# A change to a kernel

A Trainium2 kernel in raw Bass. Each change is traced through the code before it is run; then its result is given, and at the end why.

## The inputs

From the reference program:

~~~python
D_MODEL = 1024
BATCH = 1
SEQ = 1024
DEPTH = 2
DEC_BATCH = 8
DEC_SEQ = 1
PAST_LEN = 2048
PAGE_SIZE = 128
N_AB = (DEPTH + 1) // 2
N_C = DEPTH // 2
D_A = D_MODEL // 2
DK_A = 128
H_A = D_A // DK_A
DV_A = D_A // H_A
CHUNK_A = 64
D_B = D_MODEL // 2
HD_B = 64
H_B = D_B // HD_B
N_KV_B = 2
REP_B = H_B // N_KV_B
CMP_BLOCK = 32
CMP_STRIDE = 16
CMP_HIDDEN = 2 * HD_B
SEL_BLOCK = 64
N_SEL = 16
N_LOCAL = 2
WINDOW = 512
WIN_BLOCK = 128
QB_SEL = 64
D_C = D_MODEL
CHUNK_C = 128
G_C = 8
GC_DIM = D_C // G_C
D_FF = 4 * D_MODEL
A_COLS = 4 * D_A
KV_COLS = 2 * N_KV_B * HD_B
B_COLS = D_B + 3 * KV_COLS + 3 * H_B
AB_COLS = A_COLS + B_COLS
ATT_SCALE = HD_B ** -0.5
EPS = 1e-6
BIG = 1e6
kernel_name = "hgrn2_nsa_gmlp_hybrid_step"
_drawn_inputs = setup_inputs
def setup_inputs(seed: int = 0) -> dict:
    key = jax.random.key(seed)
    ks = jax.random.split(key, 32)
    nrm = lambda k, shape, scale: jax.random.normal(k, shape, jnp.float32) * scale
    n_pages = PAST_LEN // PAGE_SIZE
    n_pool = (DEC_BATCH * n_pages * 5) // 4
    w_buf = min(WINDOW, PAST_LEN)
    page_table = jax.random.permutation(ks[0], n_pool)[:DEC_BATCH * n_pages].reshape(DEC_BATCH, n_pages).astype(jnp.int32)
    return {
        "x_prompt": nrm(ks[1], (BATCH, SEQ, D_MODEL), 1.0),
        "x_sample": nrm(ks[2], (DEC_BATCH, DEC_SEQ, D_MODEL), 1.0),
        "cache_cmp_kv": nrm(ks[3], (N_AB, n_pool, PAGE_SIZE, 2, N_KV_B, HD_B), 1.0),
        "cache_sel_kv": nrm(ks[4], (N_AB, n_pool, PAGE_SIZE, 2, N_KV_B, HD_B), 1.0),
        "state_win_kv": nrm(ks[5], (N_AB, DEC_BATCH, w_buf, 2, N_KV_B, HD_B), 1.0),
        "state_hgrn": nrm(ks[6], (N_AB, DEC_BATCH, H_A, DK_A, DV_A), 0.5),
        "page_table": page_table,
        "norm_mix": 1.0 + nrm(ks[7], (DEPTH, D_MODEL), 0.1),
        "norm_ffn": 1.0 + nrm(ks[8], (DEPTH, D_MODEL), 0.1),
        "norm_final": 1.0 + nrm(ks[9], (D_MODEL,), 0.1),
        "w_in_ab": nrm(ks[10], (N_AB, D_MODEL, AB_COLS), D_MODEL ** -0.5),
        "w_out_ab": nrm(ks[11], (N_AB, D_A + D_B, D_MODEL), (D_A + D_B) ** -0.5),
        "hgrn_lower_bounds": nrm(ks[12], (N_AB, D_A), 0.5),
        "hgrn_norm": 1.0 + nrm(ks[13], (N_AB, DV_A), 0.1),
        "cmp_pe": nrm(ks[14], (N_AB, 2, CMP_BLOCK, HD_B), 0.1),
        "cmp_w1": nrm(ks[15], (N_AB, 2, CMP_BLOCK * HD_B, CMP_HIDDEN), (CMP_BLOCK * HD_B) ** -0.5),
        "cmp_w2": nrm(ks[16], (N_AB, 2, CMP_HIDDEN, HD_B), CMP_HIDDEN ** -0.5),
        "w_in_c": nrm(ks[17], (N_C, D_MODEL, 2 * D_C), D_MODEL ** -0.5),
        "ln_c_g": 1.0 + nrm(ks[18], (N_C, D_C), 0.1),
        "ln_c_b": nrm(ks[19], (N_C, D_C), 0.1),
        "w_s": nrm(ks[20], (N_C, G_C, CHUNK_C, CHUNK_C), CHUNK_C ** -0.5),
        "b_s": 1.0 + nrm(ks[21], (N_C, G_C, CHUNK_C), 0.1),
        "w_out_c": nrm(ks[22], (N_C, D_C, D_MODEL), D_C ** -0.5),
        "w_ffn1": nrm(ks[23], (DEPTH, D_MODEL, D_FF), D_MODEL ** -0.5),
        "w_ffn2": nrm(ks[24], (DEPTH, D_FF, D_MODEL), D_FF ** -0.5),
    }
def setup_inputs(seed=0):
    import zlib
    import numpy as np
    out = dict(_drawn_inputs(seed))
    spreads = {}
    factors = {}
    for name, (base, spread) in spreads.items():
        noise = np.random.default_rng([zlib.crc32(name.encode()), seed]).standard_normal(out[name].shape)
        drawn = base * np.exp(spread * noise) if base else spread * noise
        out[name] = __import__('jax').numpy.asarray(drawn.astype(out[name].dtype))
    for name, factor in factors.items():
        out[name] = (out[name] * factor).astype(out[name].dtype)
    return out
~~~

## The kernel

This version passes the check below. Parts that the changes do not touch are left out, as marked.

~~~python
from contextlib import ExitStack
import concourse.bass as bass
from concourse import mybir
F32 = mybir.dt.float32
F32R = mybir.dt.float32r
BF16 = mybir.dt.bfloat16
I32 = mybir.dt.int32
U8 = mybir.dt.uint8
ALU = mybir.AluOpType
ACT = mybir.ActivationFunctionType
AX = mybir.AxisListType
P = 128
D = 1024
SEQ = 1024
NB = 8
T = SEQ + NB
TC = T // 3
KT = D // P
NT = SEQ // P
NH = 4
HB = 8
PAST = 2048
WIN = 512
NCMP_P = 63
# ... lines 25 to 28 left out
NBASE = 0
UNIT = 1024
def build(nc, x_prompt, x_sample, cache_cmp, cache_sel, state_win, state_hgrn, page_table,
# ... lines 32 to 36 left out
    with ctx:
        A = KT * T * 4
        base = (nc.sbuf_base + 31) // 32 * 32
        R_H = base
        R_X = R_H + A
        R_W = R_X + 2 * A
        R_G = R_W + 2 * 4 * UNIT + 4 * 8 * UNIT
        R_C = R_G + 2 * A
        def at(name, off, shape, dt=F32):
            return nc.alloc_sbuf_tensor_at(name, shape, dt, offset=off)
        cpos = [R_C]
        def const(name, shape, dt=F32):
# ... lines 49 to 56 left out
        def sem(name):
            return ctx.enter_context(nc.semaphore(name))
        psum = ctx.enter_context(nc.psum_tensor("psum", [P, 8, 512], F32))
        def pset(s):
            return psum[:, 3 * s:3 * s + 3, 0:TC]
        def thirds(ap):
            return ap.rearrange("p (c t) -> p c t", c=3)
        ident = const("ident", [P, P])
# ... lines 65 to 72 left out
        epsc = const("epsc", [P, 1])
        zeroc = const("zeroc", [P, 1])
        hT = at("hT", R_H, [P, KT, T])
        xhi = at("xhi", R_X, [P, KT, T], F32R)
        xlo = at("xlo", R_X + A, [P, KT, T], F32R)
# ... lines 78 to 92 left out
        ws_raw = at("ws_raw", R_H + 8192, [P, 8, P])
        wsT = at("wsT", R_H + 12288, [P, 8, P])
        bsb = at("bsb", R_H + 16384, [P, 8, P])
        vCs = at("vCs", R_H + 20480, [NB, D])
        ws00 = at("ws00", R_H + 24576, [NB, 8])
        i8w = at("i8w", R_H + 24608, [NB, 8, NB])
        vstat = at("vstat", R_H + 24864, [P, 9, 2, 6])
        vagg = at("vagg", R_H + 25760, [P, 9, 4])
# ... lines 101 to 108 left out
        s_h0 = sem("residual_started")
        w_landed = [sem("w_landed0"), sem("w_landed1")]
        w_hi = sem("w_hi")
        w_ready = sem("w_ready")
        unit_done = sem("unit_done")
# ... lines 114 to 120 left out
        n_lo = sem("norm_lo")
        s_spill = sem("spilled")
# ... lines 123 to 127 left out
        def link(eng, ins):
            s, k = (dve_c, "dve") if eng == "dve" else (act_c, "act")
            chain[k] += 1
            ins.then_inc(s, 1)
            return s, chain[k]
# ... lines 133 to 136 left out
        phases = {}
# ... lines 138 to 144 left out
        def wcols(w, c0, width):
            return w.rearrange("(k p) n -> p k n", p=P)[:, :, c0:c0 + width]
        def sp_units(sp, first, sources, rows=8):
            for j, src in enumerate(sources):
                u = first + j
                if u >= 2:
                    sp.wait_ge(w_ready, u - 1)
                sp.dma_start(wraw[:, u % 2, :].rearrange("p (k n) -> p k n", k=rows), src)\
                    .then_inc(w_landed[u % 2], 16)
        def sp_ffn(sp, layer, first):
            w1 = w_ffn1[layer].rearrange("(k p) n -> p k n", p=P)
            w2 = w_ffn2[layer].rearrange("(k p) n -> p k n", p=P)
            with sp.Fori(0, FFG) as g:
                for j in range(8):
# ... lines 159 to 164 left out
                    slot = (first + j) % 2
# ... lines 166 to 172 left out
        def pool_split(pool, first, count):
            def unit(u, o):
                s, r = u % 4, u % 2
                pool.wait_ge(w_landed[r], o * 8 + 16 * (u // 2 + 1))
                if u >= 4:
                    pool.wait_ge(unit_done, o + (u - 3))
                elif not isinstance(o, int):
                    pool.wait_ge(unit_done, o)
                raw = wraw[:, r, :]
                pool.tensor_tensor(whl[:, s, 0, :], raw, zeroc[:, 0:1].to_broadcast([P, UNIT]),
                                   ALU.add).then_inc(w_hi, 1)
                pool.wait_ge(w_hi, o + (u + 1))
                pool.tensor_tensor(whl[:, s, 1, :], raw, whl[:, s, 0, :].bitcast(F32),
                                   ALU.subtract).then_inc(w_ready, 1)
            start = first
            if first < 4:
                for u in range(first, first + 4):
                    unit(u, 0)
                start += 4
            n = (first + count - start) // 4
            if n:
                with pool.Fori(0, n) as i:
                    for j in range(4):
                        unit(start + j, i * 4)
# ... lines 197 to 204 stand in the diff
                        last = pe.matmul(psum[:, 3 * bset + c, 0:TC], w,
                                         rhs[ah][:, k0 + k, c * TC:(c + 1) * TC],
                                         start=(k == 0 and n == 0), stop=(k == kn - 1 and n == 2))
            last.then_inc(inc, 1)
        def n_product(pe, slot, bank, tile, inc, n_inc):
            lo, m = tile * P, (P if tile < NT else NB)
# ... lines 211 to 240 left out
        def dve_norm(dve, n, final=False):
            gain = gains[:, n, :]
            n -= NBASE
            dve.wait_ge(n_std, n + 1)
            dve.reciprocal(nrs[:, :], nrs[:, :]).then_inc(n_rs, 1)
            dve.wait_ge(n_rs, n + 1)
            def y(k):
                if final and k >= 2:
                    dve.wait_ge(y_T, k - 1)
                dve.scalar_tensor_tensor(ntmp[:, k % 2, :], hT[:, k, :], gain[:, k:k + 1],
                                         nrs[:, :], ALU.mult, ALU.mult).then_inc(n_y, 1)
            if final:
                for k in range(KT):
                    y(k)
                return
            y(0)
            for k in range(KT):
                if k + 1 < KT:
                    if k >= 1:
                        dve.wait_ge(n_lo, 8 * n + k)
                    y(k + 1)
                dve.wait_ge(n_hi, 8 * n + k + 1)
                dve.tensor_tensor(xlo[:, k, :], ntmp[:, k % 2, :], xhi[:, k, :].bitcast(F32),
                                  ALU.subtract).then_inc(n_lo, 1)
# ... lines 265 to 268 left out
        f_res = sem("mlp_residual")
# ... lines 270 to 276 stand in the diff
                    if j < 2:
# ... lines 278 to 284 stand in the diff
                        pe.wait_ge(w_ready, g * 8 + (first + 4 + n // 2 + 1))
# ... lines 286 to 318 left out
        c_in = sem("gmlp_small_landed")
        c_tril = sem("gmlp_tril")
        c_wT = sem("gmlp_ws_transposed")
        c_wev = sem("gmlp_ws_ready")
        c_v = sem("gmlp_v_gelu")
        c_vn = sem("gmlp_v_normed")
        c_st = sem("gmlp_stats")
        c_sd = sem("gmlp_std")
        c_u = sem("gmlp_u_gelu")
# ... lines 328 to 330 left out
        c_lo = sem("gmlp_lo")
        c_res = sem("gmlp_residual")
        c_i8 = sem("gmlp_i8w")
        def sp_gmlp(sp):
# ... lines 335 to 340 left out
            sp.dma_start(bsb[:, :, :].rearrange("p g t -> p (g t)"),
                         b_s[0:1].rearrange("a g t -> a (g t)").to_broadcast([P, 8 * P]))\
                .then_inc(c_in, 16)
            with nc.allow_non_contiguous_dma(reason="eight numbers"):
                sp.dma_start(ws00[:, :], w_s[0, :, 0, 0:1].rearrange("g a -> a g").to_broadcast([NB, 8]))\
                    .then_inc(c_in, 16)
        def pool_gmlp(pool):
            pool.wait_ge(c_in, 16 * 5)
            pool.affine_select(out=ws_raw[:, :, :], in_=ws_raw[:, :, :], compare_op=ALU.is_ge, fill=0.0,
# ... lines 350 to 360 stand in the diff
                pe.wait_ge(w_ready, u + 2)
                for t in range(NT + 1):
                    n = pair * 9 + t
                    if n >= 6:
                        pe.wait_ge(c_v, n - 5)
# ... lines 366 to 371 stand in the diff
                    pe.wait_ge(c_v, 36)
                else:
                    pe.wait_ge(c_u, k - 1)
                t_product(pe, u % 4, k % 2, (xhi, xlo), 0, KT, P, 0, unit_done)
            pe.wait_ge(c_vn, 9)
            pe.wait_ge(c_wev, 1)
            pe.wait_ge(c_i8, 8)
            for g in range(8):
                s = 3 * (g % 2)
                if g < 2:
                    pe.wait_ge(c_u, 7 + g)
                else:
                    pe.wait_ge(c_y, g - 1)
                for c in range(NT):
                    pe.matmul(psum[:, s + c // 4, (c % 4) * P:(c % 4 + 1) * P],
# ... lines 387 to 393 stand in the diff
                if n < 2:
# ... lines 395 to 401 stand in the diff
                for t in range(NT + 1):
                    n = pair * 9 + t
                    cols = slice(256 * pair, 256 * pair + 256)
                    if t < NT:
                        act.wait_ge(part_done, part_cv + 8 * pair + t + 1)
                        act.activation(vC[:, t, cols], psum[:, n % 6, 0:256], ACT.Gelu_apprx_tanh)\
                            .then_inc(c_v, 1)
                    else:
                        act.wait_ge(unit_done, u + 2)
                        act.wait_ge(s_spill, 16 * SPILLS)
                        act.activation(vCs[:, cols], psum[0:NB, n % 6, 0:256], ACT.Gelu_apprx_tanh)\
                            .then_inc(c_v, 1)
# ... lines 414 to 431 stand in the diff
                m = P if t < NT else NB
                src = vC[:, t, :] if t < NT else vCs[:, :]
                dve.wait_ge(c_v, 27 + t + 1)
                for h in range(2):
                    s, v = link("dve", dve.bn_stats(vstat[0:m, t, h, :], src[:, 512 * h:512 * h + 512]))
# ... lines 437 to 442 stand in the diff
                m = P if t < NT else NB
                src = vC[:, t, :] if t < NT else vCs[:, :]
                s, v = link("dve", dve.tensor_scalar(src, src, vagg[0:m, t, 0:1], vagg[0:m, t, 3:4],
                                                     ALU.subtract, ALU.mult))
                dve.wait_ge(s, v)
# ... lines 448 to 453 stand in the diff
                for h in range(2):
                    s, v = link("dve", dve.tensor_tensor(
# ... lines 456 to 481 left out
        vHs = at("vHs", R_H + 16384, [NB, 512])
# ... lines 483 to 488 stand in the diff
        kvs = nc.dram_tensor("kv_scratch", [T, 768], F32, kind="Internal").ap()
        hX = at("hX", R_X, [P, 2, NH * SEQ])
        hatt = at("hatt", R_X + 32768, [P, NT, NH, P])
        bT = at("bT", R_X + 49536, [P, NH, T])
# ... lines 493 to 495 left out
        hsq = at("hsq", R_X + H, [P, 2, T])
        hrs = at("hrs", R_X + H + 8 * T, [P, 2, T])
# ... lines 498 to 504 stand in the diff
        a_st = sem("kv_stored")
# ... lines 506 to 508 left out
        a_g = sem("gates_product")
        a_gs = sem("gates_ready")
# ... lines 511 to 513 left out
        s_lm = sem("level_masks")
# ... lines 515 to 524 stand in the diff
            prompt = [cmp_prompt, sel_prompt, win_prompt]
            sample = [cmp_sample, sel_sample]
            for x in range(3):
                sp.wait_ge(a_v, 9 * (x + 3))
                cols = slice(256 * x, 256 * x + 256)
                sp.dma_start(kvs[0:SEQ, cols].rearrange("(i p) c -> p i c", p=P), kvst[:, :, :]).then_inc(a_st, 16)
                sp.dma_start(kvs[SEQ:T, cols], kvst_s[:, :]).then_inc(a_st, 16)
                dst = prompt[x][0, 0].rearrange("(i p) a g d -> p i (a g d)", p=P)
                sp.dma_start(dst, kvst[:, :, :] if x < 2 else kvst[:, 4:8, :]).then_inc(a_st, 16)
# ... lines 534 to 537 left out
                sp.dma_start(dst, kvst_s[:, :]).then_inc(a_st, 16)
# ... lines 539 to 568 stand in the diff
                              1 if t < NT else 2)
        def act_ab(act):
            act.wait_ge(s_lb0, 1)
            act.activation(lbound[:, 0, :], lbound[:, 1, :], ACT.Exp).then_inc(s_lb, 1)
            for u in range(16):
# ... lines 574 to 585 stand in the diff
            dve.wait_ge(s_lb, 1)
            s, v = link("dve", dve.reciprocal(lbound[:, 1, :], lbound[:, 0, :]))
# ... lines 588 to 592 left out
            dve.tensor_scalar(lbound[:, 1, :], lbound[:, 0, :], -1.0, 1.0, ALU.mult, ALU.add).then_inc(s_lbr, 1)
# ... lines 594 to 598 left out
            for pair in range(5):
                u = phases["ab_n"] + 2 * pair
                for t in range(NT + 1):
# ... lines 602 to 604 left out
                    src = psum[0:(P if t < NT else NB), n % 6, 0:256]
                    if t < NT:
                        dve.wait_ge(part_done, 8 * pair + t + 1)
                        dst = vH[:, t, 256 * pair:256 * pair + 256] if pair < 2 else kvst[:, t, :]
                    else:
                        dve.wait_ge(unit_done, u + 2)
                        dst = vHs[:, 256 * pair:256 * pair + 256] if pair < 2 else kvst_s[:, :]
                    dve.tensor_copy(dst, src).then_inc(a_v, 1)
# ... lines 613 to 618 stand in the diff
        g_mm = sem("level_products")
# ... lines 620 to 639 left out
        g_lo = sem("head_lo")
        g_b1 = sem("k_exponents")
        def halves(ap, m):
            return ap.rearrange("p h (n a m) -> p h n a m", a=2, m=m)
# ... lines 644 to 650 stand in the diff
            for l in range(LEVELS):
                blk, nb = 2 << l, P // (2 << l)
                u = umask[:, l, :]
                for pat, base_, cm, op in (([[-blk, nb], [0, blk]], 0, 1, ALU.is_ge),
# ... lines 655 to 657 left out
                    pool.affine_select(out=uv, in_=uv, compare_op=op, fill=0.0, base=base_, pattern=pat,
                                       channel_multiplier=cm).then_inc(s_lm, 1)
                    n += 1
                    pool.wait_ge(s_lm, n)
        LM_POOL = 1 + 3 * LEVELS
        def dve_masks(dve):
            dve.wait_ge(s_lm, LM_POOL)
            dve.tensor_copy(lmask[:, 0, :], ident[:, :]).then_inc(s_lm, 1)
            dve.tensor_copy(lmask[:, 1, :], umask[:, 0, :]).then_inc(s_lm, 1)
# ... lines 667 to 672 stand in the diff
            dve.wait_ge(a_ev, 16)
            dve.wait_ge(unit_done, phases["ab_n"] + 10)
# ... lines 675 to 681 left out
            dve.tensor_scalar(bT[:, :, :], bT[:, :, :], 1e-18, None, ALU.max).then_inc(g_f, 1)
            dve.wait_ge(g_ln, 1)
            for h in range(NH):
# ... lines 685 to 701 stand in the diff
                q, k = halves(qT[:, :, 0:SEQ], m), halves(kT[:, :, 0:SEQ], m)
# ... lines 703 to 706 left out
            def place(l):
                for c in range(NT):
                    dve.wait_ge(g_mm, 8 * l + c + 1)
                    src = psum[:, c, :].rearrange("p (h t) -> p h t", h=NH)
# ... lines 711 to 713 left out
                    else:
                        i = dve.copy_predicated(hatt[:, c, :, :],
                                                lmask[:, l:l + 1, :].to_broadcast([P, NH, P]), src)
# ... lines 717 to 728 stand in the diff
            dve.tensor_tensor(xbuf(1).rearrange("p h (c t) -> p h c t", t=P),
                              b[:, :, :, P - 1:P].to_broadcast([P, NH, NT, P]), b, ALU.subtract)\
                .then_inc(g_b1, 1)
            dve.wait_ge(g_eb, 1)
            dve.tensor_tensor(qT[:, :, 0:SEQ], qT[:, :, 0:SEQ], xbuf(0), ALU.mult).then_inc(g_q, 1)
            dve.wait_ge(g_eb, 2)
            dve.tensor_tensor(kT[:, :, 0:SEQ], kT[:, :, 0:SEQ], xbuf(1), ALU.mult).then_inc(g_k, 1)
            dve.wait_ge(g_ebl, 1)
            dve.wait_ge(a_st, 64 * 3)
            for c in range(NT):
# ... lines 739 to 742 left out
                src = psum[:, 2 + c % 2, :].rearrange("p (h e) -> p h e", h=NH)
# ... lines 744 to 766 left out
            for h in range(NH):
# ... lines 768 to 775 left out
                dve.tensor_tensor(xlo[:, h, :], gT[:, h, :], xhi[:, h, :].bitcast(F32), ALU.subtract)\
                    .then_inc(g_lo, 1)
        def act_hgrn(act):
# ... lines 779 to 785 stand in the diff
            act.activation(ebl[:, :, :], bT[:, :, 0:SEQ].rearrange("p h (c t) -> p h c t", t=P)[:, :, :, P - 1],
                           ACT.Exp).then_inc(g_ebl, 1)
            act.wait_ge(a_st, 64 * 3)
            act.wait_ge(g_b1, 1)
            act.activation(xbuf(1), xbuf(1), ACT.Exp).then_inc(g_eb, 1)
# ... lines 791 to 821 left out
        def pe_hgrn(pe):
# ... lines 823 to 883 left out
            for h in range(NH):
# ... lines 885 to 891 left out
                for c in range(3):
# ... lines 893 to 898 stand in the diff
            sp.dma_start(hSs[:, :, :, :], state_hgrn[0].rearrange("b h d e -> d b h e")).then_inc(g_sin, 16)
# ... lines 900 to 906 left out
        rows = at("rows", R_W, [P, 2, NT, 512])
# ... lines 908 to 927 left out
        m_rowp = sem("prompt_rows_landed")
# ... lines 929 to 945 left out
        def sp_cmp(sp):
            sp.wait_ge(g_S, NT)
            sp.wait_ge(g_lo, NH)
            sp.dma_start(w1c[:, :, :, :], cmp_w1[0].rearrange("k (j p) h -> p k j h", p=P)).then_inc(m_w, 16)
# ... lines 950 to 959 stand in the diff
            pool.memset(cmpmask[:, :, :], 0.0).then_inc(m_cm, 1)
            pool.wait_ge(m_cm, 1)
            pool.affine_select(out=cmpmask[:, :, :], in_=cmpmask[:, :, :], compare_op=ALU.is_ge, fill=NEG,
                               base=-31, pattern=[[P, NT], [-16, NCMP_P]], channel_multiplier=1)\
                .then_inc(m_cm, 1)
        def gather(pool, table, dst, b, sem_):
            view = table.rearrange("n (m e) a g d -> (n m) (e a g d)", e=2)
            for i in range(NT):
                pool.indirect_dma_start(out=dst[:, i, :], out_offset=None, in_=view,
                                        in_offset=bass.IndirectOffsetOnAxis(ap=idx[:, b * 8 + i:b * 8 + i + 1], axis=0))\
# ... lines 970 to 976 stand in the diff
                    pool.wait_ge(m_pr, GROUPS_BEFORE[c - 1] // 4)
                gather(pool, cache_cmp[0], rows[:, c % 2, :, :], c - 1, m_rows[c % 2])
        def wait_rows(eng, c):
            if c == 0:
                eng.wait_ge(m_rowp, 32)
# ... lines 982 to 1047 left out
        def act_cmp(act):
            act.wait_ge(m_be, 1)
            for c in range(NB + 1):
# ... lines 1051 to 1061 left out
                for k in range(2):
# ... lines 1063 to 1065 left out
                    act.activation(hid[:, k, 0:2 * nc_], psum[:, 4 + k, 0:2 * nc_], ACT.Gelu_apprx_tanh,
                                   bias=hbias[:, k:k + 1]).then_inc(m_hg, 1)
# ... lines 1068 to 1388 left out
        vhold = at("vhold", R_G, [P, NB, 16, P])
# ... lines 1390 to 1406 left out
        pnT = at("pnT", R_H + 17760, [NB, R])
# ... lines 1408 to 1425 stand in the diff
        s_wr = [sem(f"window_rows{b}") for b in range(2)]
        s_sr = [sem("selected_rows0"), sem("selected_rows1")]
        s_vh = sem("values_held")
# ... lines 1429 to 1442 left out
        def pool_sample(pool):
# ... lines 1444 to 1452 left out
            for b in range(NB):
                if b == 0:
                    pool.wait_ge(m_T, GROUPS_BEFORE[NB + 1])
                if b >= 2:
# ... lines 1457 to 1471 stand in the diff
                    pe.wait_ge(p_p, len(SOFT))
# ... lines 1473 to 1475 left out
            pe.wait_ge(sD, DVE_S["qe"])
# ... lines 1477 to 1516 left out
            for b in range(NB):
                c = slice(b * HB, b * HB + HB)
                pe.matmul(psum[:, 7, c], vcs[0:NCMP_S, b, :], ptc[0:NCMP_S, c], start=False, stop=False,
                          skip_group_check=True)
                for i in range(4):
                    last = pe.matmul(psum[:, 7, c], wrow[:, b, i, P:2 * P], pts[:, i, c], start=False, stop=False,
                                     skip_group_check=True)
            last.then_inc(sP, 1)
            for b in range(NB):
                pe.wait_ge(s_sr[b % 2], 128 * (b // 2 + 1))
                for g in range(4):
# ... lines 1528 to 1531 left out
                    for q in range(4):
                        src = srows[:, b % 2, 2 * g + q // 2, :].rearrange("p (e x) -> p e x", e=2)[:, q % 2, 0:P]
# ... lines 1534 to 1547 left out
            pe.wait_ge(sD, DVE_S["pns"])
            pe.transpose(psum[0:NB, 6, 0:R], pnew[:, :], ident[0:R, 0:R]).then_inc(sP, 1)
            pe.wait_ge(sD, DVE_S["pnsT"])
            pe.wait_ge(sA, ACT_S["pts1"])
            pe.wait_ge(s_vh, NB)
# ... lines 1553 to 1560 stand in the diff
            for g in range(2):
                for r in range(4):
                    a, z = slice(64 * g, 64 * g + 64), 64 * (r % 2)
                    c0 = (r // 2) * NB
# ... lines 1565 to 1606 left out
        def dve_sample(dve):
            def step(ins):
                ins.then_inc(sD, 1)
# ... lines 1610 to 1655 left out
            step(dve.tensor_scalar(pnew[:, :], m8, srow[:, WIN:WIN + 1], None, ALU.mult))
            dve.wait_ge(sP, PE_S["ptw"])
# ... lines 1658 to 1663 stand in the diff
                o_ = srow[:, 0:NK].rearrange("r (a e p) -> r a e p", e=2, p=P)[:, :, e, :]
# ... lines 1665 to 1675 left out
            dve.wait_ge(sP, PE_S["pnw"])
            step(dve.tensor_scalar(pnew[:, :], m8, srow[:, NK:NK + 1], None, ALU.mult))
            dve.wait_ge(sP, PE_S["pts0"])
# ... lines 1679 to 1684 stand in the diff
            step(dve.tensor_tensor(xlo[:, 4:8, SEQ:T].rearrange("p (g v) b -> p g v b", g=2),
# ... lines 1686 to 1764 left out
        SPILLS = 2
        block = ctx.enter_context(nc.Block())
        @block.sync
        def _(sp):
# ... lines 1769 to 1775 left out
                         lower_bounds[0].rearrange("(k p) -> k p", p=P)).then_inc(s_gain, 16)
# ... lines 1777 to 1782 stand in the diff
            sp_nsa(sp)
            sp_sample(sp)
            sp.wait_ge(sP, PE_S["sk%d_3" % (NB - 1)])
            sp.wait_ge(s_vh, NB)
            sp_units(sp, phases["ab_out"], [wcols(w_out_ab[0], P * j, P) for j in range(8)])
# ... lines 1788 to 1795 stand in the diff
            sp.wait_ge(c_y, 8)
# ... lines 1797 to 1807 left out
        def _(pool):
# ... lines 1809 to 1818 left out
            pool.tensor_copy(identb[:, :], ident[:, :]).then_inc(s_const, 1)
            pool.affine_select(out=causal_neg[:, :], in_=causal_neg[:, :], compare_op=ALU.is_ge, fill=NEG,
                               base=0, pattern=[[-1, P]], channel_multiplier=1).then_inc(s_const, 1)
# ... lines 1822 to 1838 stand in the diff
            act_norm(act, 0, h_first)
# ... lines 1840 to 1851 left out
            act_last(act)
# ... lines 1853 to 1862 stand in the diff
            dve_nsa(dve)
# ... lines 1864 to 1873 left out
        def _(pe):
# ... lines 1875 to 1909 left out
    for i, shape in enumerate(_OUTS):
# ... lines 1911 to 1914 left out
~~~

## The check

Each version is built for the chip and then run in the instruction-level simulator with its race detector on. The run must end, and the outputs must be finite and agree with the reference within bounds. A version can fail by a data race, a semaphore race, a deadlock, NaN or inf, wrong values, a read of memory that it has not written, or a refusal by the build. The simulator fills memory that was never written with NaN and refuses most reads of bytes that still belong to an earlier tile.

## Change 1, to the kernel above

~~~diff
--- before.py
+++ after.py
@@ -197,8 +197,10 @@
             for u in range(start + 4 * n, first + count):
                 unit(u, 0)
         PASSES = ((0, 0), (0, 1), (1, 0))
-        def t_product(pe, slot, bset, rhs, k0, kn, stride, c0, inc):
+        def t_product(pe, slot, bset, rhs, k0, kn, stride, c0, inc, tiles=None):
             for k in range(kn):
+                if tiles:
+                    pe.wait_ge(tiles[0], tiles[1] + k + 1)
                 for n, (wh, ah) in enumerate(PASSES):
                     w = whl[:, slot, wh, k * stride + c0:k * stride + c0 + P]
                     for c in range(3):
@@ -270,7 +272,7 @@
         GROUPS = 2 * FFG
         def pe_ffn(pe, layer, first):
             g0 = layer * FFG
-            pe.wait_ge(n_lo, 8 * (2 * layer + 1 - NBASE) + 8)
+            normed = (n_lo, 8 * (2 * layer + 1 - NBASE))
             with pe.Fori(0, FFG) as g:
                 for j in range(4):
                     pe.wait_ge(w_ready, g * 8 + (first + j + 1))
@@ -278,7 +280,8 @@
                         pe.wait_ge(f_res, g * 8 + (g0 * 8 + (j - 1 if g0 else 0)))
                     else:
                         pe.wait_ge(f_rel, g * 4 + (g0 * 4 + j - 1))
-                    t_product(pe, (first + j) % 4, j % 2, (xhi, xlo), 0, KT, P, 0, unit_done)
+                    t_product(pe, (first + j) % 4, j % 2, (xhi, xlo), 0, KT, P, 0, unit_done,
+                              normed if j == 0 else None)
                 pe.wait_ge(f_act, g * 4 + (g0 * 4 + 4))
                 for n in range(8):
                     if n % 2 == 0:
@@ -350,11 +353,6 @@
                                base=0, pattern=[[0, 8], [-1, P]], channel_multiplier=1)\
                 .then_inc(c_tril, 1)
         def pe_gmlp(pe):
-            pe.wait_ge(c_tril, 1)
-            for g in range(8):
-                last = pe.transpose(psum[:, 6 + g // 4, (g % 4) * P:(g % 4 + 1) * P],
-                                    ws_raw[:, g, :], ident[:, :])
-            last.then_inc(c_wT, 1)
             pe.wait_ge(n_lo, 8 * (2 - NBASE) + 8)
             for pair in range(4):
                 u = phases["c_v"] + 2 * pair
@@ -366,6 +364,12 @@
                     n_product(pe, u % 4, n % 6, t, part_done if t < NT else unit_done,
                               1 if t < NT else 2)
             for k in range(KT):
+                if k == 1:
+                    pe.wait_ge(c_tril, 1)
+                    for g in range(8):
+                        last = pe.transpose(psum[:, 6 + g // 4, (g % 4) * P:(g % 4 + 1) * P],
+                                            ws_raw[:, g, :], ident[:, :])
+                    last.then_inc(c_wT, 1)
                 u = phases["c_u"] + k
                 pe.wait_ge(w_ready, u + 1)
                 if k < 2:
@@ -387,7 +391,6 @@
                               vC[:, c, g * P:(g + 1) * P], wsT[:, g, :], start=True, stop=True)
                 pe.matmul(psum[:, s + 2, 0:NB], vCs[:, g * P:(g + 1) * P], i8w[:, g, :],
                           start=True, stop=True).then_inc(c_mix, 1)
-            pe.wait_ge(c_lo, 8)
             for n in range(KT):
                 u = phases["c_out"] + n
                 pe.wait_ge(w_ready, u + 1)
@@ -395,7 +398,7 @@
                     pe.wait_ge(c_y, 7 + n)
                 else:
                     pe.wait_ge(c_res, n - 1)
-                t_product(pe, u % 4, n % 2, (xhi, xlo), 0, KT, P, 0, unit_done)
+                t_product(pe, u % 4, n % 2, (xhi, xlo), 0, KT, P, 0, unit_done, (c_lo, 0) if n == 0 else None)
         def act_gmlp(act):
             for pair in range(4):
                 u = phases["c_v"] + 2 * pair
@@ -414,18 +417,14 @@
             for k in range(KT):
                 act.wait_ge(unit_done, phases["c_u"] + k + 1)
                 act.activation(thirds(uT[:, k, :]), pset(k % 2), ACT.Gelu_apprx_tanh).then_inc(c_u, 1)
-            act.wait_ge(c_st, 9)
-            act.activation(vagg[:, :, 2], vagg[:, :, 1], ACT.Sqrt, bias=epsc[:, 0:1]).then_inc(c_sd, 1)
+                if k == 0:
+                    act.wait_ge(c_st, 9)
+                    act.activation(vagg[:, :, 2], vagg[:, :, 1], ACT.Sqrt, bias=epsc[:, 0:1]).then_inc(c_sd, 1)
             for g in range(8):
                 act.wait_ge(c_y, g + 1)
                 act.activation(xhi[:, g, :], uT[:, g, :], ACT.Copy).then_inc(c_hi, 1)
         def dve_gmlp(dve):
-            dve.wait_ge(c_wT, 1)
-            dve.tensor_copy(wsT[:, :, :].rearrange("p (a g) t -> p a (g t)", a=2), psum[:, 6:8, :])\
-                .then_inc(c_wev, 1)
-            for g in range(8):
-                dve.tensor_scalar(i8w[:, g, :], ident[0:NB, 0:NB], ws00[:, g:g + 1], None, ALU.mult)\
-                    .then_inc(c_i8, 1)
+            dve.wait_ge(s_spill, 16 * SPILLS)
             s, v = link("dve", dve.memset(vagg[:, :, :], 1.0))
             dve.wait_ge(s, v)
             for t in range(NT + 1):
@@ -437,6 +436,7 @@
                 dve.wait_ge(s, v)
                 dve.bn_aggr(vagg[0:m, t, 0:2], vstat[0:m, t, :, :]).then_inc(c_st, 1)
             dve.wait_ge(c_sd, 1)
+            dve.wait_ge(c_in, 16 * 5)
             s, v = link("dve", dve.reciprocal(vagg[:, :, 3], vagg[:, :, 2]))
             dve.wait_ge(s, v)
             for t in range(NT + 1):
@@ -448,6 +448,12 @@
                 s, v = link("dve", dve.tensor_tensor(src, src, lng[0:m, :], ALU.mult))
                 dve.wait_ge(s, v)
                 dve.tensor_tensor(src, src, lnb[0:m, :], ALU.add).then_inc(c_vn, 1)
+            dve.wait_ge(c_wT, 1)
+            dve.tensor_copy(wsT[:, :, :].rearrange("p (a g) t -> p a (g t)", a=2), psum[:, 6:8, :])\
+                .then_inc(c_wev, 1)
+            for g in range(8):
+                dve.tensor_scalar(i8w[:, g, :], ident[0:NB, 0:NB], ws00[:, g:g + 1], None, ALU.mult)\
+                    .then_inc(c_i8, 1)
             for g in range(8):
                 b = 3 * (g % 2)
                 dve.wait_ge(c_mix, g + 1)
@@ -483,6 +489,7 @@
         gates = at("gates", R_H + 18432, [P, 9, 24])
         kvst = at("kvst", R_H + 19296, [P, NT, 256])
         kvst_s = at("kvst_s", R_H + 27488, [NB, 256])
+        gateT = at("gateT", R_H + 19296, [24, T])
         wg_raw = at("wg_raw", R_H + 28512, [P, KT, 24])
         wg_hi = at("wg_hi", R_H + 29280, [P, KT, 24], F32R)
         wg_lo = at("wg_lo", R_H + 30048, [P, KT, 24], F32R)
@@ -498,7 +505,7 @@
         lmask = const("lmask", [P, 8, P], U8)
         fs = const("fs", [P, NH, NB])
         ebl = const("ebl", [P, NH, NT])
-        umask = at("umask", R_X + 32768, [P, 8, P])
+        umask = at("umask", R_G + A + 12 * T, [P, 8, P])
         LEVELS = 7
         a_ev = sem("ab_evacuated")
         a_v = sem("ab_token_evacuated")
@@ -515,10 +522,12 @@
         T_COLS = [0, 3 * 512, 512, 4 * 512]
         N_COLS = [1024, 1280, 2560, 2816, 3072]
         def sp_ab(sp):
+            w = w_in_ab[0]
+            units = [wcols(w, T_COLS[j // 4] + P * (j % 4), P) for j in range(16)]
+            sp_units(sp, phases["ab_t"], units[:4])
             sp.wait_ge(n_lo, 8)
             sp.dma_start(h_spill, hT[:, :, :].rearrange("p k t -> p (k t)")).then_inc(s_spill, 16)
-            w = w_in_ab[0]
-            sp_units(sp, phases["ab_t"], [wcols(w, T_COLS[j // 4] + P * (j % 4), P) for j in range(16)])
+            sp_units(sp, phases["ab_t"] + 4, units[4:])
             sp.wait_ge(s_spill, 16)
             sp.dma_start(wg_raw[:, :, :], wcols(w, 3328, 24)).then_inc(a_wg, 16)
             sp_units(sp, phases["ab_n"], [wcols(w, N_COLS[j // 2] + P * (j % 2), P) for j in range(10)])
@@ -539,30 +548,39 @@
             store(sp, win_sample[0, :, 0:WIN - 1].rearrange("b t a g d -> b (t a g d)"),
                   state_win[0, :, 1:WIN].rearrange("b t a g d -> b (t a g d)"))
         def pe_ab(pe):
-            pe.wait_ge(n_lo, 8)
             first = phases["ab_t"]
             assert first == 0
             for u in range(16):
                 pe.wait_ge(w_ready, u + 1)
                 if u >= 2:
                     pe.wait_ge(a_ev, u - 1)
-                t_product(pe, u % 4, u % 2, (xhi, xlo), 0, KT, P, 0, unit_done)
+                t_product(pe, u % 4, u % 2, (xhi, xlo), 0, KT, P, 0, unit_done, (n_lo, 0) if u == 0 else None)
             pe.wait_ge(a_wgs, 1)
-            for t in range(NT + 1):
-                lo, m = t * P, (P if t < NT else NB)
-                for k in range(KT):
-                    for n, (wh, ah) in enumerate(PASSES):
-                        last = pe.matmul(psum[0:m, 6, 24 * t:24 * t + 24], (xhi, xlo)[ah][:, k, lo:lo + m],
-                                         (wg_hi, wg_lo)[wh][:, k, :], start=(k == 0 and n == 0),
-                                         stop=(k == KT - 1 and n == 2))
+            pe.wait_ge(a_ev, 15)
+            for k in range(KT):
+                for n, (wh, ah) in enumerate(PASSES):
+                    for c in range(3):
+                        last = pe.matmul(psum[0:24, c, 0:TC], (wg_hi, wg_lo)[wh][:, k, :],
+                                         (xhi, xlo)[ah][:, k, c * TC:(c + 1) * TC],
+                                         start=(k == 0 and n == 0), stop=(k == KT - 1 and n == 2))
             last.then_inc(a_g, 1)
             for pair in range(5):
                 u = phases["ab_n"] + 2 * pair
                 pe.wait_ge(w_ready, u + 2)
+                if pair == 4:
+                    pe.wait_ge(a_gs, 3)
                 for t in range(NT + 1):
                     n = pair * 9 + t
-                    if n == 0 or n == 3:
-                        pe.wait_ge(a_ev, 15 if n == 0 else 16)
+                    if n == 0:
+                        pe.wait_ge(a_gs, 1)
+                    if n == 3:
+                        pe.wait_ge(a_ev, 16)
+                    if n == 6:
+                        for i in range(NT + 1):
+                            m = P if i < NT else NB
+                            last = pe.transpose(psum[0:m, 6, 24 * i:24 * i + 24], gateT[:, i * P:i * P + m],
+                                                ident[0:24, 0:24])
+                        last.then_inc(a_g, 1)
                     if n >= 6:
                         pe.wait_ge(a_v, n - 5)
                     n_product(pe, u % 4, n % 6, t, part_done if t < NT else unit_done,
@@ -574,12 +592,16 @@
                 act.wait_ge(unit_done, u + 1)
                 kind, j = u // 4, u % 4
                 dst = (qT, gT, kT, qB)[kind]
+                if u == 4:
+                    act.wait_ge(s_lm, LM_POOL + 8)
                 act.activation(thirds(dst[:, j, :]), pset(u % 2), (ACT.Silu, ACT.Silu, ACT.Sigmoid, ACT.Copy)[kind],
                                scale=0.125 if kind == 3 else 1.0).then_inc(a_ev, 1)
             act.wait_ge(a_g, 1)
-            act.activation(gates[:, 0:8, :], psum[:, 6, 0:192].rearrange("p (t c) -> p t c", t=8), ACT.Sigmoid)\
+            act.activation(thirds(gateT[:, :]), psum[0:24, 0:3, 0:TC], ACT.Sigmoid).then_inc(a_gs, 1)
+            act.wait_ge(a_g, 2)
+            act.activation(gates[:, 0:8, :], psum[:, 6, 0:192].rearrange("p (t c) -> p t c", t=8), ACT.Copy)\
                 .then_inc(a_gs, 1)
-            act.activation(gates[0:NB, 8, :], psum[0:NB, 6, 192:216], ACT.Sigmoid).then_inc(a_gs, 1)
+            act.activation(gates[0:NB, 8, :], psum[0:NB, 6, 192:216], ACT.Copy).then_inc(a_gs, 1)
         def dve_ab(dve):
             small_lb = small[:, 5 * KT + 1:5 * KT + 1 + NH]
             dve.tensor_tensor(lbound[:, 1, :], small_lb, small_lb, ALU.subtract).then_inc(s_lb0, 1)
@@ -613,6 +635,7 @@
         g_f = sem("decay_clamped")
         g_ln = sem("decay_log")
         g_b = sem("decay_summed")
+        g_scan = sem("decay_scanned")
         g_sub = sem("level_exponents")
         g_exp = sem("level_decays")
         g_mul = sem("level_operands")
@@ -644,7 +667,6 @@
         def xbuf(l):
             return hX[:, l % 2, :].rearrange("p (h t) -> p h t", h=NH)
         def pool_masks(pool):
-            pool.wait_ge(s_h0, 16)
             pool.memset(umask[:, :, :], 1.0).then_inc(s_lm, 1)
             pool.wait_ge(s_lm, 1)
             n = 1
@@ -667,6 +689,17 @@
             for l in range(1, LEVELS):
                 dve.tensor_tensor(lmask[:, l + 1, :], umask[:, l, :], umask[:, l - 1, :], ALU.subtract)\
                     .then_inc(s_lm, 1)
+        def pool_exponents(pool):
+            pool.wait_ge(g_scan, 1)
+            for l in range(1, LEVELS + 1):
+                m = 1 << (l - 1)
+                b, x = halves(bT[:, :, 0:SEQ], m), halves(xbuf(l), m)
+                shape = [P, NH, SEQ // (2 * m), m]
+                ref = b[:, :, :, 0, m - 1:m].to_broadcast(shape)
+                if l >= 3:
+                    pool.wait_ge(g_mm, 8 * (l - 1))
+                pool.tensor_tensor(x[:, :, :, 1, :], b[:, :, :, 1, :], ref, ALU.subtract).then_inc(g_sub, 1)
+                pool.tensor_tensor(x[:, :, :, 0, :], ref, b[:, :, :, 0, :], ALU.subtract).then_inc(g_sub, 1)
         def dve_hgrn(dve):
             dve.wait_ge(s_lm, LM_POOL + 8)
             dve.wait_ge(s_lbr, 1)
@@ -685,17 +718,10 @@
                 for c in range(NT):
                     x = bT[:, h, c * P:(c + 1) * P]
                     last = dve.tensor_tensor_scan(x, ones[:, :], x, 0.0, ALU.mult, ALU.add)
-                    s, v = link("dve", last)
-            dve.wait_ge(s, v)
-            def exponents(l):
-                m = 1 << (l - 1)
-                b, x = halves(bT[:, :, 0:SEQ], m), halves(xbuf(l), m)
-                shape = [P, NH, SEQ // (2 * m), m]
-                ref = b[:, :, :, 0, m - 1:m].to_broadcast(shape)
-                if l >= 3:
-                    dve.wait_ge(g_mm, 8 * (l - 1))
-                link("dve", dve.tensor_tensor(x[:, :, :, 1, :], b[:, :, :, 1, :], ref, ALU.subtract))
-                dve.tensor_tensor(x[:, :, :, 0, :], ref, b[:, :, :, 0, :], ALU.subtract).then_inc(g_sub, 1)
+                    if h < NH - 1 or c < NT - 1:
+                        link("dve", last)
+            last.then_inc(g_scan, 1)
+            dve.wait_ge(g_scan, 1)
             def operands(l):
                 m = 1 << (l - 1)
                 x = halves(xbuf(l), m)
@@ -717,12 +743,9 @@
                     i.then_inc(g_cp, 1)
                 if l < LEVELS:
                     dve.wait_ge(g_cp, 8 * (l + 1))
-            exponents(1)
             place(0)
             for l in range(1, LEVELS + 1):
                 operands(l)
-                if l < LEVELS:
-                    exponents(l + 1)
                 place(l)
             dve.wait_ge(g_mm, 8 * (LEVELS + 1))
             b = bT[:, :, 0:SEQ].rearrange("p h (c t) -> p h c t", t=P)
@@ -779,7 +802,7 @@
             act.wait_ge(g_f, 1)
             act.activation(bT[:, :, :], bT[:, :, :], ACT.Ln).then_inc(g_ln, 1)
             for l in range(1, LEVELS + 1):
-                act.wait_ge(g_sub, l)
+                act.wait_ge(g_sub, 2 * l)
                 act.activation(xbuf(l), xbuf(l), ACT.Exp).then_inc(g_exp, 1)
             act.wait_ge(g_mm, 8 * LEVELS)
             act.activation(xbuf(0), bT[:, :, 0:SEQ], ACT.Exp).then_inc(g_eb, 1)
@@ -893,6 +916,12 @@
                     last = pe.matmul(psum[:, 3 * (h % 2) + c, 0:TC], ones[:, :], hsq[:, h % 2, c * TC:(c + 1) * TC],
                                      start=True, stop=True)
                 last.then_inc(g_sum, 1)
+        def sp_rows(sp):
+            sp.wait_ge(unit_done, phases["ab_n"] + 10)
+            sp.wait_ge(a_st, 64 * 3)
+            for e in range(2):
+                sp.dma_start(rows[:, 0, 0:4, 256 * e:256 * e + 256],
+                             kvs[0:SEQ, 0:256].rearrange("(m p e) c -> e p m c", p=P, e=2)[e]).then_inc(m_rowp, 16)
         def sp_hgrn(sp):
             sp.wait_ge(g_q, 1)
             sp.wait_ge(g_k, 1)
@@ -950,10 +979,6 @@
             sp.dma_start(w2c[:, :, :], cmp_w2[0].rearrange("k p d -> p k d")).then_inc(m_w, 16)
             sp.dma_start(pe_rows[:, :], cmp_pe[0].rearrange("k (j e) d -> (k j) (e d)", e=2)).then_inc(m_w, 16)
             sp.dma_start(kvnew[:, :], kvs[SEQ:T, :]).then_inc(m_w, 16)
-            sp.wait_ge(w_ready, phases["ab_n"] + 10)
-            for e in range(2):
-                sp.dma_start(rows[:, 0, 0:4, 256 * e:256 * e + 256],
-                             kvs[0:SEQ, 0:256].rearrange("(m p e) c -> e p m c", p=P, e=2)[e]).then_inc(m_rowp, 16)
         def pool_index(pool):
             pool.iota(iot[:, :], pattern=[[0, 1]], base=0, channel_multiplier=1,
                       allow_small_or_imprecise_dtypes=True).then_inc(m_io, 1)
@@ -970,7 +995,6 @@
                     .then_inc(sem_, 16)
         def pool_cmp(pool):
             pool.wait_ge(m_ix, 2)
-            pool.wait_ge(g_lo, NH)
             pool.wait_ge(unit_done, phases["ab_n"] + 10)
             for c in range(1, NB + 1):
                 if c >= 2:
@@ -1408,18 +1432,19 @@
         kn = at("kn", R_H + 18016, [P, 2, NB])
         srow = at("srow", R_H + 19328, [R, NK + 1])
         pts = at("pts", R_H + 27552, [P, 16, R])
+        o8 = at("o8", R_H + 19328, [HB, NB, P])
         osb = at("osb", R_H + 31648, [P, R])
         q_scr = nc.dram_tensor("q_scratch", [NB, 512], F32, kind="Internal").ap()
         g_scr = nc.dram_tensor("gate_scratch", [NB, 24], F32, kind="Internal").ap()
         def steps(*names):
             return {n: i + 1 for i, n in enumerate(names)}
         PE_S = steps("qs", "qm", "kn", "cmp", "imp", "ptc", *[f"wk{b}" for b in range(NB)], "win",
-                     "ptw", "pnw", *[f"sk{b}_{g}" for b in range(NB) for g in range(4)], "sel", "pts0", "pts1", "pns", "out",
+                     "ptw", "pnw", *[f"sk{b}_{g}" for b in range(NB) for g in range(4)], "sel", "pts0", "pts1", "pns", "vals", "out",
                      "shift")
         ACT_S = steps("qs", "qm", "cmp", *[f"wk{b}" for b in range(NB)], "win",
                       *[f"sk{b}_{g}" for b in range(NB) for g in range(4)], "sel", "pts1", "hi")
         DVE_S = steps("m8", "gg", "qe", "kn", "cmpmax", "pcs", "pgsel", "cmpw", "ptc", "winmax", "winp", "pnw",
-                      "ptw", "pnwT", "selmax", "selp", "pns", "pts0", "pnsT", "osb", "lo")
+                      "ptw", "pnwT", "selmax", "selp", "pns", "pts0", "pnsT", "o8", "osb", "lo")
         sP, sA, sD = sem("sample_pe"), sem("sample_act"), sem("sample_dve")
         s_qd = sem("sample_q_out")
         s_qr = sem("sample_q_rows")
@@ -1457,15 +1482,12 @@
                     pool.wait_ge(sP, PE_S[f"sk{b - 2}_3"])
                     pool.wait_ge(s_vh, b - 1)
                 gather(pool, cache_sel[0], srows[:, b % 2, :, :], b, s_sr[b % 2])
-                if b >= 1:
-                    hold(pool, b - 1)
-            hold(pool, NB - 1)
-        def hold(pool, b):
-            pool.wait_ge(s_sr[b % 2], 128 * (b // 2 + 1))
+        def hold(dve, b):
+            dve.wait_ge(s_sr[b % 2], 128 * (b // 2 + 1))
             if b == 0:
-                pool.wait_ge(sP, PE_S["pnw"])
+                dve.wait_ge(sP, PE_S["pnw"])
             src = srows[:, b % 2, :, :].rearrange("p i (e x) -> p (i e) x", e=2)[:, :, P:2 * P]
-            pool.tensor_copy(vhold[:, b, :, :], src).then_inc(s_vh, 1)
+            dve.tensor_copy(vhold[:, b, :, :], src).then_inc(s_vh, 1)
         def pe_sample(pe):
             for u in range(4):
                 if u == 0:
@@ -1553,8 +1575,13 @@
             for b in range(NB):
                 c = slice(b * HB, b * HB + HB)
                 for i in range(16):
-                    pe.matmul(psum[:, 7, c], vhold[:, b, i, :], pts[:, i, c], start=False, stop=False,
-                              skip_group_check=True)
+                    last = pe.matmul(psum[0:HB, b // 4, (b % 4) * P:(b % 4 + 1) * P], pts[:, i, c], vhold[:, b, i, :],
+                                     start=(i == 0), stop=(i == 15))
+            last.then_inc(sP, 1)
+            pe.wait_ge(sD, DVE_S["o8"])
+            for b in range(NB):
+                pe.matmul(psum[:, 7, b * HB:(b + 1) * HB], o8[:, b, :], ident[0:HB, 0:HB], start=False, stop=False,
+                          skip_group_check=True)
             pe.matmul(psum[:, 7, 0:R], kvnew[:, 384:512], pnT[:, :], start=False, stop=True, skip_group_check=True)\
                 .then_inc(sP, 1)
             pe.wait_ge(sD, DVE_S["osb"])
@@ -1658,6 +1685,8 @@
             step(dve.tensor_copy(pts[:, 0:4, :].rearrange("p i r -> p (i r)"), psum[:, 4, 0:4 * R]))
             dve.wait_ge(s_pn, 1)
             step(dve.tensor_copy(pnT[:, :], psum[0:NB, 5, 0:R]))
+            for b in range(NB):
+                hold(dve, b)
             dve.wait_ge(sP, PE_S["sel"])
             for e in range(2):
                 s_ = psum[0:R, 0:4, :].rearrange("r a (x e p) -> r (a x) e p", x=2, e=2)[:, :, e, :]
@@ -1679,6 +1708,8 @@
             step(dve.tensor_copy(pts[:, 0:8, :].rearrange("p i r -> p (i r)"), psum[:, 4, :]))
             dve.wait_ge(sP, PE_S["pns"])
             step(dve.tensor_copy(pnT[:, :], psum[0:NB, 6, 0:R]))
+            dve.wait_ge(sP, PE_S["vals"])
+            step(dve.tensor_copy(o8[:, :, :].rearrange("r (a b) d -> r a (b d)", a=2), psum[0:HB, 0:2, :]))
             dve.wait_ge(sP, PE_S["out"])
             step(dve.tensor_copy(osb[:, :], psum[:, 7, 0:R]))
             dve.wait_ge(sA, ACT_S["hi"])
@@ -1777,6 +1808,7 @@
             sp.dma_start(pt[:, :], page_table.rearrange("b n -> (b n)").unsqueeze(0).to_broadcast([P, P]))\
                 .then_inc(m_pt, 16)
             sp_ab(sp)
+            sp_rows(sp)
             sp_hgrn(sp)
             sp_cmp(sp)
             sp.wait_ge(s_out, stores[0])
@@ -1788,8 +1820,8 @@
             sp.wait_ge(sA, ACT_S["hi"])
             sp.dma_start(hT[:, :, :].rearrange("p k t -> p (k t)"), h_spill).then_inc(s_reload, 16)
             sp_ffn(sp, 0, phases["ffn0"])
+            sp_units(sp, phases["c_v"], [wcols(w_in_c[0], D + P * j, P) for j in range(8)])
             sp_gmlp(sp)
-            sp_units(sp, phases["c_v"], [wcols(w_in_c[0], D + P * j, P) for j in range(8)])
             sp_units(sp, phases["c_u"], [wcols(w_in_c[0], P * j, P) for j in range(8)])
             sp_units(sp, phases["c_out"], [wcols(w_out_c[0], P * j, P) for j in range(8)])
             sp.wait_ge(c_mix, 8)
@@ -1822,17 +1854,20 @@
             pool.affine_select(out=window_neg[:, :], in_=window_neg[:, :], compare_op=ALU.is_gt, fill=NEG,
                                base=0, pattern=[[1, P]], channel_multiplier=-1).then_inc(s_const, 1)
             pool.wait_ge(s_const, 10)
+            pool_index(pool)
+            pool_split(pool, phases["ab_t"], 4)
             pool_masks(pool)
-            pool_index(pool)
-            pool_split(pool, phases["ab_t"], 26)
+            pool_split(pool, phases["ab_t"] + 4, 22)
+            pool_exponents(pool)
             pool_cmp(pool)
             pool_sample(pool)
             pool.wait_ge(sP, PE_S["sk%d_3" % (NB - 1)])
             pool.wait_ge(sA, ACT_S["sk%d_3" % (NB - 1)])
             pool.wait_ge(sP, PE_S["sel"])
             pool_split(pool, phases["ab_out"], 8 + 64)
+            pool_split(pool, phases["c_v"], 8)
             pool_gmlp(pool)
-            pool_split(pool, phases["c_v"], 88)
+            pool_split(pool, phases["c_u"], 80)
         @block.scalar
         def _(act):
             act.wait_ge(s_const, N_CONST)
@@ -1853,10 +1888,10 @@
         @block.vector
         def _(dve):
             dve_first(dve)
+            dve_norm(dve, 0)
             dve_masks(dve)
             dve_iota(dve)
             dve_index(dve)
-            dve_norm(dve, 0)
             dve_ab(dve)
             dve_hgrn(dve)
             dve_cmp(dve)
~~~

### Trace

1. Hunks in order.
- `t_product` gains `tiles`, a per-k wait. `pe_ffn` and the first `c_out` unit use it (`n_lo`, `c_lo`), as does ab unit 0.
- gmlp: weight transposes (banks 6, 7) move to k==1 of c_u. `Sqrt` moves after c_u k==0. The `wsT` and `i8w` work moves behind the normalisation on DVE, with `s_spill` and `c_in` waits added.
- `gateT` [24,T] is added at R_H+19296, and `umask` moves to R_G+A+12T. `sp_ab` issues four units before `n_lo`.
- Gates are now produced transposed in banks 0-2, passed through a sigmoid, then PE-transposed into bank 6. `a_g` reaches 2 and `a_gs` reaches 3.
- Level exponents move from DVE to Pool (`g_scan`; `g_sub` two per level).
- `sp_rows` moves before `sp_hgrn`; `pool_cmp` drops `g_lo`.
- `hold` moves from Pool to DVE. Selected values go through `o8`, with steps "vals" and "o8".
- Queue order: gmlp weights before `sp_gmlp`; Pool split into 4+22 and 8+80; masks after the norm on DVE.

2. `t_product` with `tiles=(n_lo, base)`: k=0 waits base+1, k=7 waits base+8. `n_lo` is incremented by the subtract, which follows `dve.wait_ge(n_hi, 8 * n + k + 1)`, so xhi[k] and xlo[k] both exist. Could banks 0-2 still hold the norm's sums? `dve_norm` starts after `n_std`, so the sums were consumed before `n_lo` moves. Output evacuation needs unit_done, hence k=7, hence all eight tiles; norm scratch under the outputs is finished. Inside `Fori` the level is constant and already met on later trips.

3. gmlp queue order: can SP stall before the spill? `sp_units(c_v)` ends with u=c_v+7, which waits w_ready >= c_v+6, so Pool must split unit c_v+5, which needs unit_done >= c_v+2, i.e. pair 0 complete. PE tile n=8 waits c_v >= 3, and tiles 0-2 do not need `s_spill`. SP therefore reaches `sp_gmlp`. Unit c_v+6 needs pair 1, whose n=17 needs c_v >= 12 and so the spill, issued by then. No cycle appears.

4. Pool then runs `pool_gmlp` (c_in 80) before c_u weights; SP issues those loads before c_u units. PE k==1 waits c_tril. ACT after c_u k=0 waits c_st 9; DVE needs only c_v 36, `s_spill`, and its own chain. DVE then takes c_sd, c_in, normalises, and waits c_wT. PE's mixing waits c_vn 9, c_wev, c_i8. The graph is acyclic. Banks 6, 7 are outside n%6 and both sets. `vagg` lies over hT, and the old protection through c_wT is replaced by `dve.wait_ge(s_spill, 16 * SPILLS)`. `lng`, `lnb`, `ws00` are covered by c_in 80.

5. c_out: c_lo wait per k for n==0, later n follow on the same queue with c_lo already 8. Bank reuse still waits c_y.

6. Weight start: `pool_split(0,4)` does units 0-3 with n=0. `pool_split(4,22)`: start 4, n=5, units 4..23, then 24, 25. For i=1, unit 4 waits w_landed 32+48=80, five loads of ring 0 (units 0,2,4,6,8), correct for unit 8. `(98,8)` gives n=2, `(106,80)` gives n=20. SP's units 2, 3 need w_ready 1, 2, which Pool gives without `n_lo`. `pool_index` shows iota and cmpmask with waits only on its own m_cm, so Pool does not wait for the later `dve_index`.

7. `umask`: 4096 bytes at R_G+A+12T = one row of T floats (4128) in the second half of R_G, ending at R_G+A+16480. Who else owns it early? Norm scratch declarations are left out; 12T equals `ntmp` (8T) plus `nrs` (4T), but that placement is unseen. ACT's `u == 4` wait on LM_POOL+8 = 22+8 = 30 matches 1+21 Pool increments and 2+6 DVE ones. The `s_h0` wait is dropped along with the former place in R_X.

8. Gates: PE waits a_ev 15, so u=14 has left banks 0-2. Each bank has its own start at k=0, n=0. ACT writes gateT after a_g 1; PE n==0 waits a_gs 1, which frees the banks and makes gateT readable; n==3 waits a_ev 16. At n==6 nine transposes of [24,m] write bank 6, columns 0..215, last m=8 from column 1024. ACT copies on a_g 2. gateT (19296..23424) lies over kvst: first kvst write is pair 2, after a later part_done, and the Trainium skill's tensor engine page states matmuls complete in order. A reader of `gates` with an old level of 2 would be a question, but PE waits a_gs 3 in pair 4, so unit_done ab_n+10 carries it.

9. Exponents: g_scan comes from the last scan; DVE is a strict FIFO per the same skill page, and the earlier code likewise let ACT trust only the second subtract. Pool l=1 writes xbuf(1), l=2 xbuf(0), l=3 waits g_mm 16, meaning levels 0 and 1 are consumed; l=7 waits 48, level 5 consumed. ACT waits 2*l, both halves. Does l=2 now run before level 0's products? It lacks the former g_mm 8; level 0 has no `operands(0)`, so xbuf(0) is not shown as its operand, though the PE lines are left out. ACT's later xbuf(0) write waits g_mm 56, past Pool's l=6. Pool operands are SBUF, four dims with a broadcast.

10. `rows` (32 KiB at R_W) is filled before hgrn ends. All 26 units are finished by unit_done ab_n+10, and kvs by a_st 192. Visible hgrn buffers lie in R_X, R_H, R_G or const space; lines 493-495 are left out, so a resident of R_W cannot be excluded.

11. `hold` on DVE: hold(b) waits s_sr; gather b waits s_vh b-1, i.e. hold(b-2). DVE reaches hold after pnwT; the printed sk and gather waits need nothing of DVE after hold. No mixed increments: gather b+2 follows hold(b). Weight reloads over srows still follow SP's `s_vh, NB`, and Pool inherits it through w_landed.

12. Values: groups of 16 matmuls run one after another into banks 0, 1, partitions 0-7; a later start clears bits, not finished data. Bank scores were read before pnsT and pts1, both awaited. o8 lies over srow, whose readers precede "vals". The [8,128]ᵀ by 8×8 identity product gives [128,8] in bank 7, columns b*8. Step tables match code order: pns, vals, out and pnsT, o8, osb.

13. No fault follows from the printed lines. The riskiest new accesses are the early `umask` and early `rows` writes; `act.wait_ge(s_lm, LM_POOL + 8)` and `unit_done, phases["ab_n"] + 10` close the visible sides. The forecast is a pass, with a data race over an unseen neighbour as the residual risk.

Verdict before the run: it passes the check (chance of passing: 77 in 100).

### Result

The version passed the check.

## Why change 1 passed

A near version failed with a data race:

~~~text
PsumBankConflict: PSUM bank conflict (core 0): PE WRITE(psum) and the earlier Activation READ(psum) both use PSUM bank 6, partitions 0-31, and nothing orders them: the earlier instruction is Activation instruction #37 and engine PE is only synchronized with Activation instructions through #36.
Prior Instruction I-1342 : ACT Activation out=[dt.float32@gates_92_set+192:[[216, 8], [1, 24]]] in=[dt.float32@psum_set+3264:[[4096, 8], [1, 24]], 0, 1, 0] func=ActivationFunctionType.Copy  update:S[gates_ready]++1
[cut]
~~~

From that version to this one:

~~~diff
--- before.py
+++ after.py
@@ -568,4 +568,6 @@
                 u = phases["ab_n"] + 2 * pair
                 pe.wait_ge(w_ready, u + 2)
+                if pair == 4:
+                    pe.wait_ge(a_gs, 3)
                 for t in range(NT + 1):
                     n = pair * 9 + t
~~~

The riskiest place is bank 6. `a_gs` now counts three ACT instructions: the `gateT` sigmoid at 1, the eight-tile copy out of bank 6 at 2, and the `gates[0:NB, 8, :]` copy at 3. The token products use only banks 0 to 5 (`n % 6`), so the next bank 6 writer is likely a level product in `pe_hgrn`: `place` reads all eight banks as `psum[:, c, :]`.

The near version lacked `pe.wait_ge(a_gs, 3)` under `if pair == 4:`. Its message names the read at psum+3264, which is 6·512+192, going to gates+192: exactly the third ACT step, #37. PE was synchronized only through #36, the copy at level 2. That fits a left-out wait still at the old final count of 2, though the PE instruction and that wait are not printed.

In this version the wait stands on PE's own queue before pair 4's products, so every later PE write follows both copies. The rule, from the message and the PSUM page: two engines may not use one bank and quadrant unordered.

On a chip. No chip run of this version is shown, and a pass in the simulator leaves that open.

The trace in hindsight. The forecast was right. Step 8 decided it: it asked about "an old level of 2" and closed it with the wait for 3 in pair 4. It spoke of readers of `gates`, whereas the near run failed on PE writing bank 6 over an ACT read; the same wait covers both. Step 13 ranked `umask` and `rows` as riskiest and did not list this place. One figure in step 7 is wrong: 12T bytes is 12384, three rows of T floats, not one row of 4128; its end at R_G+A+16480 is right, and nothing rests on the slip. Steps 7, 9 and 10 rested partly on left-out lines (scratch owners, level 0 operands, residents of R_W), and step 3 on the unseen spill. The pass settles those doubts for the simulator only.

To carry over. When a change adds increments to a semaphore, recheck every wait for its old final count, and before the next use of a shared PSUM bank look for a wait on the writing engine that covers the last reader.
